# A change to a kernel

A Trainium2 kernel in Tile for eight cores. Each change is traced through the code before it is run; then its result is given, and at the end why.

## The inputs

From the reference program:

~~~python
D_MODEL = 1024
BATCH = 1
SEQ = 1024
DEPTH = 1
D_CONV = D_MODEL // 2
CONV_GROUPS = 8
CONV_WIDTH = 3
N_HEADS = 8
HEAD_DIM = 64
N_KV = 2
HPG = N_HEADS // N_KV
D_ATTN = N_HEADS * HEAD_DIM
D_MIX = D_CONV + D_ATTN
KV_DIM = N_KV * HEAD_DIM
CMP_LEN = 32
CMP_STRIDE = 16
CMP_HIDDEN = 2 * HEAD_DIM
SEL_LEN = 64
TOP_N = 16
WINDOW = 512
Q_BLOCK = 128
D_FF = -(-8 * D_MODEL // (3 * 256)) * 256
D_IN = 3 * D_CONV + D_ATTN + 6 * KV_DIM + 3 * N_HEADS
NEG = -1e30
FORCE = 1e9
kernel_name = "hybrid_conv_nsa_sandwich_adaln"
_drawn_inputs = setup_float32
def setup_float32(seed: int = 0) -> dict:
    key = jax.random.key(0)
    ks = jax.random.split(key, 24)
    f32 = jnp.float32
    L = DEPTH
    def nrm(k, shape, s):
        return jax.random.normal(k, shape, f32) * s
    def gain(k, shape):
        return 1.0 + 0.02 * jax.random.normal(k, shape, f32)
    return {
        "x": nrm(ks[0], (BATCH, SEQ, D_MODEL), 1.0),
        "c": nrm(ks[1], (BATCH, D_MODEL), 1.0),
        "w_mod": nrm(ks[2], (L, D_MODEL, 6 * D_MODEL), 0.5 * D_MODEL ** -0.5),
        "b_mod": nrm(ks[3], (L, 6 * D_MODEL), 0.01),
        "g_pre_mix": gain(ks[4], (L, D_MODEL)),
        "w_in": nrm(ks[5], (L, D_MODEL, D_IN), D_MODEL ** -0.5),
        "conv_w": nrm(ks[6], (L, CONV_WIDTH, D_CONV), CONV_WIDTH ** -0.5),
        "pos_cmp": nrm(ks[7], (L, CMP_LEN, HEAD_DIM), 0.1),
        "w_ck1": nrm(ks[8], (L, CMP_LEN, HEAD_DIM, CMP_HIDDEN), (CMP_LEN * HEAD_DIM) ** -0.5),
        "w_ck2": nrm(ks[9], (L, CMP_HIDDEN, HEAD_DIM), CMP_HIDDEN ** -0.5),
        "w_cv1": nrm(ks[10], (L, CMP_LEN, HEAD_DIM, CMP_HIDDEN), (CMP_LEN * HEAD_DIM) ** -0.5),
        "w_cv2": nrm(ks[11], (L, CMP_HIDDEN, HEAD_DIM), CMP_HIDDEN ** -0.5),
        "g_conv_out": gain(ks[12], (L, D_CONV)),
        "g_attn_out": gain(ks[13], (L, D_ATTN)),
        "w_out": nrm(ks[14], (L, D_MIX, D_MODEL), D_MIX ** -0.5),
        "g_post_mix": gain(ks[15], (L, D_MODEL)),
        "g_pre_ffn": gain(ks[16], (L, D_MODEL)),
        "w_gate": nrm(ks[17], (L, D_MODEL, D_FF), D_MODEL ** -0.5),
        "w_up": nrm(ks[18], (L, D_MODEL, D_FF), D_MODEL ** -0.5),
        "w_down": nrm(ks[19], (L, D_FF, D_MODEL), D_FF ** -0.5),
        "g_post_ffn": gain(ks[20], (L, D_MODEL)),
    }
def setup_float32(seed=0):
    import zlib
    import numpy as np
    out = dict(_drawn_inputs(seed))
    spreads = {}
    factors = {'b_mod': 3.569,
     'g_pre_mix': 6.708,
     'pos_cmp': 3.848,
     'g_conv_out': 28.447,
     'g_attn_out': 28.659,
     'g_post_mix': 8.0,
     'g_pre_ffn': 22.236,
     'g_post_ffn': 35.063}
    for name, (base, spread) in spreads.items():
        noise = np.random.default_rng([zlib.crc32(name.encode()), seed]).standard_normal(out[name].shape)
        drawn = base * np.exp(spread * noise) if base else spread * noise
        out[name] = __import__('jax').numpy.asarray(drawn.astype(out[name].dtype))
    for name, factor in factors.items():
        out[name] = (out[name] * factor).astype(out[name].dtype)
    return out
def setup_inputs():
    return {k: jnp.asarray(v).astype(jnp.bfloat16) for k, v in setup_float32(0).items()}
~~~

## The kernel

This version passes the check below.

~~~python
from contextlib import ExitStack
import numpy as np
from concourse import mybir
import concourse.bass as bass
from concourse.libnrt import PhysicalAddress, logical_to_physical_core_id, get_dma_mask_from_physical
RG = [list(range(8))]
ALL = ("core_a", "core_b", "hbm")
NEGV = -1e30
F32 = mybir.dt.float32
BF = mybir.dt.bfloat16
FP = mybir.dt.float16
AF = mybir.ActivationFunctionType
OP = mybir.AluOpType
AX = mybir.AxisListType
EPS = 1e-6
LNEXP = "natural_log_exp_and_others"
def input_shard_spec():
    return {
        "x": (None, ALL, None),
        "c": (None, ALL),
        "w_mod": (None, ALL, None),
        "w_gate": (None, None, "hbm"),
        "w_up": (None, None, "hbm"),
        "w_down": (None, "hbm", None),
    }
def _tables():
    i = np.arange(128)
    ce = 16 * np.arange(64) + 31
    aug = np.zeros((8, 7, 8, 3, 128), np.float32)
    augc = np.zeros((8, 7, 128), np.float32)
    a = np.arange(8)[:, None] * np.ones((1, 128))
    b = np.ones((8, 1)) * i[None, :]
    for h in range(8):
        sl = 2.0 ** -(h + 1)
        aug[h, 3, :, 0] = sl
        aug[h, 4, :, 0] = sl
        aug[h, 5, :, 0] = -sl * 128 * a
        aug[h, 6, :, 0] = -sl * b
        for s in (1, 2):
            aug[h, s - 1, :, s] = 1.0
            aug[h, 3, :, s] = 128 * a
            aug[h, 4, :, s] = b
            aug[h, 5, :, s] = 1.0
            aug[h, 6, :, s] = 1.0
        augc[h, 2, :63] = 1.0
        augc[h, 3, :63] = 128 * (ce[:63] // 128)
        augc[h, 4, :63] = ce[:63] % 128
        augc[h, 5, :63] = 1.0
        augc[h, 6, :63] = 1.0
    return np.concatenate([aug.reshape(8, 7, 3072), augc], axis=2).astype(np.float16)
def _targets(arm):
    me = int(arm) % 128
    r = arm.logical % 8
    base = arm.logical - r
    def to(d):
        ph = logical_to_physical_core_id(base + d, 0)
        mask = 0xFFFF if d == r else get_dma_mask_from_physical(me, ph)
        return PhysicalAddress.from_phys(ph).pnc, mask
    def back(d):
        ph = logical_to_physical_core_id(base + d, 0)
        return 0xFFFF if d == r else get_dma_mask_from_physical(ph, me)
    return r, to, back
def kernel(tc, ins, outs):
    nc = tc.nc
    PE, ACT, DVE, POOL, SP = nc.tensor, nc.scalar, nc.vector, nc.gpsimd, nc.sync
    out = outs[0]
    aug_d = nc.inline_tensor(_tables())
    def after(i, *deps):
        for d in deps:
            tc.add_manual_dep(i.ins, d.ins.name,
                              mybir.DependencyInfo(mybir.DependencyClass.Sync, mybir.DependencyReason.DATA),
                              reason="pacing of the weight loads")
    with ExitStack() as st:
        wp = st.enter_context(tc.sbuf_pool(name="wp", bufs=1))
        ap = st.enter_context(tc.sbuf_pool(name="ap", bufs=1))
        wk = st.enter_context(tc.sbuf_pool(name="wk", bufs=2))
        st.enter_context(tc.manual_schedule())
        banks = ExitStack()
        pool = {"ps": banks.enter_context(tc.psum_pool(name="ppA", bufs=8))}
        def ps(name, shape=(128, 512), dt=F32):
            return pool["ps"].tile(list(shape), dt, name=name, tag="ps")
        def ps2(name, tag):
            return pool["po"].tile([128, 8, 128], F32, name=name, tag=tag)
        def T(shape, dt, name, tag=None):
            return ap.tile(list(shape), dt, name=name, tag=tag or name)
        cT = T([128, 1], BF, "cT")
        SP.dma_start(out=cT[:], in_=ins["c"][0, :].rearrange("(p o) -> p o", o=1))
        wm1 = wp.tile([128, 2048], BF, name="wm1", tag="wm1")
        ACT.dma_start(out=wm1[:], in_=ins["w_mod"][0, :, 0:2048])
        ACT.preload_act_table_set(LNEXP)
        xin = T([128, 1024], BF, "xin")
        SP.dma_start(out=xin[:], in_=ins["x"][0, :, :])
        vecr = T([100, 128], BF, "vecr")
        def vload(eng, nm, r0, n):
            eng.dma_start(out=vecr[r0:r0 + n, :], in_=ins[nm][0, :].rearrange("(r p) -> r p", p=128))
        vload(SP, "b_mod", 0, 48)
        vload(SP, "g_pre_mix", 48, 8)
        win_v = ins["w_in"][0].rearrange("(k p) n -> p k n", p=128)
        w_q = wp.tile([128, 8, 512], BF, name="w_q", tag="wA")
        SP.dma_start(out=w_q[:, :, 0:256], in_=win_v[:, :, 1536:1792])
        def wload(name, lo, hi, tag, gate=None):
            t = wp.tile([128, 8, hi - lo], BF, name=name, tag=tag)
            i = SP.dma_start(out=t[:], in_=win_v[:, :, lo:hi])
            if gate is not None:
                after(i, gate)
            return t
        posr = T([32, 2, 64], BF, "posr")
        vecr2 = T([44, 128], BF, "vecr2")
        def vload2(eng, nm, r0, n):
            eng.dma_start(out=vecr2[r0:r0 + n, :], in_=ins[nm][0, :].rearrange("(r p) -> r p", p=128))
        ones = T([128, 128], BF, "ones")
        DVE.memset(ones[:], 1.0)
        epsc = T([128, 1], F32, "epsc")
        DVE.memset(epsc[:], EPS)
        onef = T([128, 1], F32, "onef")
        DVE.memset(onef[:], 1.0)
        zer = T([128, 512], BF, "zer")
        DVE.memset(zer[:], 0.0)
        identb = T([128, 128], BF, "identb")
        ident = identb[:]
        identf = T([128, 128], FP, "identf")
        def aff(dst, src, pattern, base, cm, op, fill):
            POOL.affine_select(dst, src, pattern, op, fill, base=base, channel_multiplier=cm)
        aff(ident, zer[:, 0:128], [[-1, 128]], 0, 1, OP.not_equal, 1.0)
        DVE.tensor_copy(identf[:], ident)
        def sigmoid(dst, src, scale=1.0):
            DVE.tensor_scalar(dst, src, scale, -80.0, OP.mult, OP.max)
            ACT.activation(dst, dst, AF.Exp, scale=-1.0)
            DVE.tensor_scalar(dst, dst, 1.0, None, OP.add)
            DVE.reciprocal(dst, dst)
        def rstd_of(ss, n, scale, name):
            r = wk.tile([128, n], F32, name="r_" + name)
            ACT.activation(r[:], ss, AF.Ln, scale=scale, bias=epsc[:])
            ACT.activation(r[:], r[:], AF.Exp, scale=-0.5)
            return r
        th = T([128, 1], F32, "th")
        sigmoid(th[:], cT[:])
        sT = T([128, 2], BF, "sT")
        DVE.tensor_tensor(th[:], th[:], cT[:], OP.mult)
        DVE.tensor_copy(sT[:, 0:1], th[:])
        DVE.tensor_tensor(sT[:, 1:2], th[:], sT[:, 0:1], OP.subtract)
        def mod_mm(w, n, name):
            p = ps("p" + name)
            for x in range(n):
                PE.matmul(p[:, 2 * x:2 * x + 2], w[:, x * 128:(x + 1) * 128], sT[:], start=True, stop=True)
            sm = T([128, n], F32, "sm" + name)
            i = DVE.tensor_reduce(sm[:], p[:, 0:2 * n].rearrange("p (n t) -> p n t", t=2), AX.X, OP.add)
            return sm, i
        def mod_gather(sm, n, name):
            sg = T([128, 8, n], F32, "sg" + name)
            with tc.collective(replica_groups=RG, shared_outs=[sg[:]], sems=1) as cc:
                (s,) = cc.sems
                inc = cc.remote_dma_broadcast_einops(sg[:], sm[:], remote_sem=s, repeat="R p f -> S p R f")
                cc.wait_inc(s, inc, acquire=[sg[:]])
            return sg
        def mod_sum(sg, n, name):
            mo = T([128, n], F32, "mo" + name)
            DVE.tensor_reduce(mo[:], sg[:].rearrange("p r f -> p f r"), AX.X, OP.add)
            return mo
        def warm(n, p=None):
            p = p or ps("warm")[:]
            for i in range(n):
                PE.matmul(p, zer[:, 0:128], zer[:], start=True, stop=True)
        warm(7)
        sm1, mm1i = mod_mm(wm1, 16, "m1")
        sg1 = mod_gather(sm1, 16, "m1")
        w_kv = wp.tile([128, 8, 792], BF, name="w_kv", tag="wE")
        after(SP.dma_start(out=w_q[:, :, 256:512], in_=win_v[:, :, 1792:2048]), mm1i)
        for lo, hi in ((256, 512), (512, 792), (0, 256)):
            SP.dma_start(out=w_kv[:, :, lo:hi], in_=win_v[:, :, 2048 + lo:2048 + hi])
        pid = SP.partition_id()
        recv = T([128, 8, 3, 128], FP, "recv")
        DVE.memset(recv[64:128], 0.0)
        SP.dma_start(out=recv[64:71].rearrange("p a b c -> p (a b c)"),
                     in_=aug_d[bass.ds(pid, 1), :, 0:3072].rearrange("a p f -> (a p) f"))
        kc = T([128, 128], FP, "kc")
        DVE.memset(kc[:], 0.0)
        SP.dma_start(out=kc[64:71, :], in_=aug_d[bass.ds(pid, 1), :, 3072:3200].rearrange("a p f -> (a p) f"))
        w1 = wp.tile([128, 32, 128], BF, name="w1", tag="w1")
        w1v = [ins[nm][0].rearrange("l d h -> d l h") for nm in ("w_ck1", "w_cv1")]
        SP.dma_start(out=w1[0:64, 0:16], in_=w1v[0][:, 0:16])
        w2 = T([128, 2, 64], BF, "w2")
        SP.dma_start(out=posr[:], in_=ins["pos_cmp"][0][:, None, :].broadcast_to([32, 2, 64]))
        SP.dma_start(out=vecr2[28:40, :], in_=ins["conv_w"][0].rearrange("w (r p) -> (w r) p", p=128))
        for nm, r0, n in (("g_pre_ffn", 0, 8), ("g_post_mix", 8, 8), ("g_post_ffn", 16, 8), ("g_conv_out", 24, 4), ("g_attn_out", 40, 4)):
            vload2(SP, nm, r0, n)
        pv = ps("pv", (128, 1024), BF)
        PE.transpose(pv[:, 0:56], vecr[0:56, :], ident[0:56, 0:56])
        vec = T([128, 56], F32, "vec")
        DVE.tensor_copy(vec[:], pv[:, 0:56])
        warm(4)
        junk = T([128, 1024], BF, "junk")
        ss0 = T([128, 1], F32, "ss0")
        ACT.activation(junk[:], xin[:], AF.Square, accum_out=ss0[:])
        rx = rstd_of(ss0[:], 1, 1.0 / 1024, "x")
        xn = T([128, 1024], FP, "xn")
        DVE.tensor_scalar(xn[:], xin[:], rx[:], None, OP.mult)
        def transpose8(src):
            pts = [ps("ptx", (128, 8, 128), FP), ps("ptx", (128, 8, 128), FP)]
            for i in range(8):
                PE.transpose(pts[i // 5][:, i % 5, :], src[:, i * 128:(i + 1) * 128], identf[:])
            return pts
        ssx = T([128, 1], F32, "ssx")
        DVE.tensor_scalar(ssx[:], ss0[:], 1.0 / 1024, EPS, OP.mult, OP.add)
        ptx = transpose8(xn)
        warm(3)
        mo1 = mod_sum(sg1, 16, "m1")
        mc1 = T([128, 16], F32, "mc1")
        DVE.tensor_tensor(mc1[:], mo1[:], vec[:, 0:16], OP.add)
        A1 = T([128, 8], F32, "A1")
        DVE.scalar_tensor_tensor(A1[:], mc1[:, 8:16], 1.0, vec[:, 48:56], OP.add, OP.mult)
        def evac_T(dst, pt, A, B):
            for i in range(8):
                if i < 5:
                    DVE.tensor_scalar(dst[:, i, :], pt[0][:, i, :], A[:, i:i + 1], B[:, i:i + 1], OP.mult, OP.add)
                else:
                    ACT.activation(dst[:, i, :], pt[1][:, i - 5, :], AF.Identity, scale=A[:, i:i + 1], bias=B[:, i:i + 1])
        hT = T([128, 8, 128], FP, "hT")
        evac_T(hT, ptx, A1, mc1[:, 0:8])
        t1 = T([64, 8, 3, 128], FP, "t1", "t1")
        t4 = T([128, 8, 128], FP, "t4", "t4")
        t2 = T([128, 8, 133], BF, "t2")
        masks = T([128, 4, 128], BF, "masks")
        m_diag, m_far, mT_diag, mT_far = [masks[:, i, :] for i in range(4)]
        aff(m_diag, zer[:, 0:128], [[-1, 128]], 0, 1, OP.is_ge, NEGV)
        aff(m_far, zer[:, 0:128], [[1, 128]], 0, -1, OP.is_gt, NEGV)
        aff(mT_diag, zer[:, 0:128], [[1, 128]], 0, -1, OP.is_ge, NEGV)
        aff(mT_far, zer[:, 0:128], [[-1, 128]], 0, 1, OP.is_gt, NEGV)
        cmq = T([128, 8, 64], BF, "cmq", "cmq")
        zer8 = T([128, 8, 128], BF, "zer8", "x2")
        POOL.memset(zer8[:], 0.0)
        aff(cmq[:], zer8[:, :, 0:64], [[128, 8], [-16, 64]], -31, 1, OP.is_ge, NEGV)
        cmT = T([128, 8, 128], BF, "cmT", "cmT")
        aff(cmT[:], zer8[:], [[128, 8], [1, 128]], -31, -16, OP.is_ge, NEGV)
        POOL.memset(cmT[:, 0, 0:31], 0.0)
        anyv = T([128, 1], F32, "anyv")
        aff(anyv[:], onef[:], [[1, 1]], -31, 1, OP.is_ge, 0.0)
        aff(cmq[:, 0, :], cmq[:, 0, :], [[0, 64]], -31, 1, OP.is_ge, 0.0)
        POOL.memset(t2[:, :, 64:65], 1.0)
        POOL.memset(t2[:, :, 129:130], 1.0)
        vcs = T([64, 65], BF, "vcs")
        POOL.memset(vcs[:, 64:65], 1.0)
        def proj(w, c0, dst):
            for k in range(8):
                PE.matmul(dst, w[:, k, c0:c0 + 128], hT[:, k, :], start=(k == 0), stop=(k == 7))
        for n in (0, 1):
            pq = ps("pq", (128, 4, 128))
            for i in (0, 1):
                proj(w_q, (2 * n + i) * 128, pq[:, i, :])
            for half in (0, 1):
                src, dst = pq[64 * half:64 * half + 64, 0:2, :], t1[:, 4 * n + half:4 * n + 4:2, 0, :]
                if n == 0:
                    ACT.mul(dst, src, 0.125)
                else:
                    DVE.tensor_scalar(dst, src, 0.125, None, OP.mult)
        gth = T([128, 24], F32, "gth")
        t1v = t1[:].rearrange("p (g n) b f -> p g n b f", g=2)
        pvs = [ps("pvs"), ps("pvw")]
        for b, c0, c1, n, eng in ((0, 256, 384, 128, DVE.tensor_copy), (1, 512, 640, 152, ACT.copy)):
            p = ps("pk")[:, 0:128]
            proj(w_kv, c0, p)
            eng(t1[:, 0, b + 1, :], p[0:64])
            eng(t1[:, 4, b + 1, :], p[64:128])
            DVE.tensor_copy(t1v[:, :, 1:4, b + 1, :], t1v[:, :, 0:1, b + 1, :].broadcast_to([64, 2, 3, 128]))
            for k in range(8):
                PE.matmul(pvs[b][:, 0:n], hT[:, k, :], w_kv[:, k, c1:c1 + n], start=(k == 0), stop=(k == 7))
            if b == 0:
                ACT.copy(t2[:, :, 0:64].rearrange("p (g n) f -> p g n f", g=2),
                         pvs[b][:, 0:128].rearrange("p (g f) -> p g f", g=2)[:, :, None, :].broadcast_to([128, 2, 4, 64]))
        sigmoid(gth[:], pvs[1][:, 128:152])
        ACT.copy(t2[:, :, 65:129].rearrange("p (g n) f -> p g n f", g=2),
                 pvs[1][:, 0:128].rearrange("p (g f) -> p g f", g=2)[:, :, None, :].broadcast_to([128, 2, 4, 64]))
        for b, c0, eng in ((0, 0, DVE.tensor_copy), (1, 128, ACT.copy)):
            p = ps("pk2")[:, 0:128]
            proj(w_kv, c0, p)
            eng(t4[64 * b:64 * b + 64, 0, :], p[0:64])
            eng(t4[64 * b:64 * b + 64, 4, :], p[64:128])
        t4v = t4[:].rearrange("p (g n) f -> p g n f", g=2)
        t4_last = DVE.tensor_copy(t4v[:, :, 1:4, :], t4v[:, :, 0:1, :].broadcast_to([128, 2, 3, 128]))
        t2_last = DVE.tensor_copy(t2[:, :, 130:133], gth[:].rearrange("p (h c) -> p h c", c=3))
        warm(4)
        after(SP.dma_start(out=w1[0:64, 16:32], in_=w1v[0][:, 16:32]), t4_last)
        after(SP.dma_start(out=w1[64:128], in_=w1v[1]), t2_last)
        SP.dma_start(out=w2[:, 0, :], in_=ins["w_ck2"][0])
        SP.dma_start(out=w2[:, 1, :], in_=ins["w_cv2"][0])
        kcv = T([128, 8, 128], FP, "kcv", "kcv")
        V = T([128, 8, 133], BF, "V")
        A2A = "R p S f -> S p R f"
        with tc.collective(replica_groups=RG, shared_outs=[recv[0:64], kcv[:], V[:]], sems=3) as cc:
            s1, s2, s3 = cc.sems
            i1 = cc.remote_dma_broadcast_einops(recv[0:64].rearrange("p a b c -> p a (b c)"),
                                                t1[:].rearrange("p a b c -> p a (b c)"), remote_sem=s1, rearrange=A2A)
            i2 = cc.remote_dma_broadcast_einops(kcv[:], t4[:], remote_sem=s2, rearrange=A2A)
            i3 = cc.remote_dma_broadcast_einops(V[:], t2[:], remote_sem=s3, rearrange=A2A)
            cc.wait_inc(s1, i1, acquire=[recv[0:64]])
            cc.wait_inc(s2, i2, acquire=[kcv[:]])
            cc.wait_inc(s3, i3, acquire=[V[:]])
        banks.close()
        pool["ps"] = banks.enter_context(tc.psum_pool(name="ppB", bufs=3))
        pool["po"] = po = banks.enter_context(tc.psum_pool(name="poB", bufs=1))
        nmall = T([128, 8, 4], FP, "nmall")
        def lo_of(b, j):
            return 0 if b == 1 else max(0, j - 4)
        def p1_mm(dst, j, b):
            qj = recv[:, j, 0, :]
            lo = lo_of(b, j)
            n = j + 1 - lo
            first = None
            for c0 in range(0, n, 4):
                c1 = min(c0 + 4, n)
                mks = [(i, m_diag if lo + i == j else m_far) for i in range(c0, c1)
                       if lo + i == j or (b == 2 and lo + i == j - 4)]
                mm = PE.matmul(dst[:, c0:c1, :], qj, recv[:, lo + c0:lo + c1, b, :], start=True, stop=not mks)
                first = first or mm
                for x, (i, mk) in enumerate(mks):
                    PE.matmul(dst[:, i, :], ident, mk, start=False, stop=(x == len(mks) - 1))
            return first
        def p1_qk(j, b):
            n = j + 1 - lo_of(b, j)
            dst = ps2(f"s1{b}", "s1a" if b == 1 else "s1b")
            first = p1_mm(dst, j, b)
            DVE.tensor_reduce(nmall[:, j, b - 1:b], dst[:, 0:n, :].rearrange("p a b -> p (a b)"), AX.X, OP.max, negate=True)
            return first
        def p1_lo(j):
            dst = ps2("s1l", "s1a")
            for b in (1, 2):
                p1_mm(dst[:, 4 * b - 4:4 * b, :], j, b)
            DVE.tensor_reduce(nmall[:, j, 0:2], dst[:].rearrange("p (b a) f -> p b (a f)", b=2)[:, :, 0:(j + 1) * 128],
                              AX.X, OP.max, negate=True)
        def p1_c4(j0):
            pc_ = ps("s1c", (128, 4, 128))
            for x in range(4):
                PE.matmul(pc_[:, x, 0:63], recv[:, j0 + x, 0, :], kc[:, 0:63], start=True, stop=False)
                PE.matmul(pc_[:, x, 0:63], ident, cmq[:, j0 + x, 0:63], start=False, stop=True)
            DVE.tensor_reduce(nmall[:, j0:j0 + 4, 2], pc_[:, :, 0:63], AX.X, OP.max, negate=True)
        def put_pair(p):
            pn = ps("pn", (128, 8, 128), FP)
            for x in (0, 1):
                PE.transpose(pn[0:3, x, :], nmall[:, 2 * p + x, 0:3], identf[:])
            DVE.tensor_copy(recv[64:67, 2 * p:2 * p + 2, 0, :], pn[0:3, 0:2, :])
        def put_m(j, n=3):
            pn = ps("pn", (128, 1024), FP)
            PE.transpose(pn[0:n, 0:128], nmall[:, j, 0:n], identf[:])
            DVE.tensor_copy(recv[64:64 + n, j, 0, :], pn[0:n, 0:128])
        Yf = T([128, 8, 64], F32, "Yf")
        ysend = T([128, 8, 64], BF, "ysend")
        units = []
        for p in (3, 2, 1, 0):
            tiles = [(j, b, i) for j in (2 * p + 1, 2 * p) for b in (1, 2) for i in range(lo_of(b, j), j + 1)]
            tiles += [(2 * p + 1, 0, 0), (2 * p, 0, 0)]
            units += [(p, x, tiles[x:x + 4], x + 4 >= len(tiles)) for x in range(0, len(tiles), 4)]
        es, os_ = {}, {}
        def score(g):
            p_ = ps("s2", (128, 4, 128))
            e = wk.tile([128, 4, 128], BF, name="e", bufs=4)
            u = units[g][2]
            if g < 2:
                PE.matmul(p_[:], zer[:, 0:128], zer[:].rearrange("p (a b) -> p a b", a=4), start=True, stop=True)
            for x, (j, b, i) in enumerate(u):
                if b == 0:
                    lhsT, mk = kc[:], cmT[:, j, :]
                else:
                    lhsT = recv[:, i, b, :]
                    mk = mT_diag if i == j else (mT_far if b == 2 and i == j - 4 else None)
                PE.matmul(p_[:, x, :], lhsT, recv[:, j, 0, :], start=True, stop=(mk is None))
                if mk is not None:
                    PE.matmul(p_[:, x, :], ident, mk, start=False, stop=True)
            ACT.activation(e[:, 0:len(u), :], p_[:, 0:len(u), :], AF.Exp)
            es[g] = e
        gt = T([128, 8, 3], F32, "gt")
        def sums(g):
            p, x0, u, last = units[g]
            if x0 == 0:
                os_[p] = po.tile([128, 2, 3, 65], F32, name="o", tag="o" if p else "s1a")
            o = os_[p]
            for x, (j, b, i) in enumerate(u):
                if b == 0:
                    PE.matmul(o[:, j - 2 * p, 0, :], es[g][0:63, x, :], vcs[0:63, :], start=True, stop=True)
                else:
                    PE.matmul(o[:, j - 2 * p, b, :], es[g][:, x, :], V[:, i, 65 * b - 65:65 * b], start=(i == lo_of(b, j)),
                              stop=(i == j))
            if last:
                if p:
                    osb = wk.tile([128, 2, 3, 65], F32, name="osb")
                    ACT.copy(osb[:], o[:])
                    o = osb
                scale = ynorm(4, 8, POOL) if p == 1 else None
                combine(p, o)
                if scale:
                    scale()
        def combine(p, o):
            eng = POOL if p else DVE
            js = slice(2 * p, 2 * p + 2)
            co = wk.tile([128, 2, 3], F32, name="co")
            ow = wk.tile([128, 2, 3, 64], F32, name="ow")
            DVE.reciprocal(co[:], o[:, :, :, 64])
            (eng if p > 1 else DVE).tensor_tensor(co[:], co[:], gt[:, js, :], OP.mult)
            for e, x0, x1_ in ([(POOL, 0, 1), (DVE, 1, 2)] if p == 1 else [(eng, 0, 2)]):
                e.tensor_tensor(ow[:, x0:x1_], o[:, x0:x1_, :, 0:64],
                                co[:, x0:x1_, :, None].broadcast_to([128, x1_ - x0, 3, 64]), OP.mult)
            eng.tensor_tensor(Yf[:, js, :], ow[:, :, 0, :], ow[:, :, 1, :], OP.add)
            eng.tensor_tensor(Yf[:, js, :], Yf[:, js, :], ow[:, :, 2, :], OP.add)
            if p > 1:
                eng.tensor_tensor(sqj[:, js, :], Yf[:, js, :], Yf[:, js, :], OP.mult)
            for j in (2 * p, 2 * p + 1):
                if p == 1:
                    ACT.activation(sqj[:, j, :], Yf[:, j, :], AF.Square, accum_out=ssy[:, j:j + 1])
                elif p == 0:
                    DVE.scalar_tensor_tensor(sqj[:, j, :], Yf[:, j, :], 1.0, Yf[:, j, :], OP.mult, OP.mult,
                                             accum_out=ssy[:, j:j + 1])
        ssy = T([128, 8], F32, "ssy")
        sqj = T([128, 8, 64], F32, "sqj")
        def ynorm(lo, hi, eng):
            n = hi - lo
            if lo:
                DVE.tensor_reduce(ssy[:, lo:hi], sqj[:, lo:hi, :], AX.X, OP.add)
            r = rstd_of(ssy[:, lo:hi], n, 1.0 / 64, f"a{lo}")
            return lambda: eng.tensor_tensor(ysend[:, lo:hi, :], Yf[:, lo:hi, :], r[:, :, None].broadcast_to([128, n, 64]), OP.mult)
        first_qk = p1_qk(7, 1)
        p1_qk(7, 2)
        warm(3)
        u = T([128, 2, 64], F32, "cu")
        u2 = T([128, 2, 64], F32, "cu2")
        u3 = T([128, 2, 64], F32, "cu3")
        hcm = T([128, 2, 64], FP, "hcm")
        kp = []
        posT = T([128, 32], BF, "posT")
        vc2 = T([128, 44], F32, "vc2")
        cdiag = T([128, 12, 128], BF, "cdiag")
        def consts():
            pv2 = ps("pv2", (128, 1024), BF)
            PE.transpose(pv2[:, 0:32], posr[:].rearrange("p a b -> p (a b)"), ident[0:32, 0:32])
            PE.transpose(pv2[:, 32:76], vecr2[:], ident[0:44, 0:44])
            DVE.tensor_copy(posT[:], pv2[:, 0:32])
            DVE.tensor_copy(vc2[:], pv2[:, 32:76])
            for h in (0, 1):
                kt = T([128, 64, 16], FP, f"kp{h}")
                POOL.tensor_tensor(kt[:], kcv[:].rearrange("p r (c l) -> p (r c) l", l=16),
                                   posT[:, None, 16 * h:16 * h + 16].broadcast_to([128, 64, 16]), OP.add)
                kp.append(kt[:].rearrange("p c l -> p (c l)"))
            for i in range(12):
                POOL.tensor_scalar(cdiag[:, i, :], ident, vc2[:, 28 + i:29 + i], None, OP.mult)
        def cmp_mm():
            ph = [ps("phk"), ps("phv")]
            half = [slice(0, 64), slice(64, 128)]
            for l in range(32):
                for b in (0, 1):
                    PE.matmul(ph[b][:, 0:63], w1[half[b], l, :], kp[l // 16][half[b], l:l + 16 * 62 + 1:16],
                              start=(l == 0), stop=(l == 31))
            C = 2 * 0.7978845608028654
            vb, wb = u2[:, :, 0:63], u3[:, :, 0:63]
            for b in (0, 1):
                DVE.tensor_scalar(u2[:, b, 0:63], ph[b][:, 0:63], -7.4, None, OP.max)
            for b in (0, 1):
                ACT.copy(u[:, b, 0:63], ph[b][:, 0:63])
            DVE.scalar_tensor_tensor(wb, vb, 0.044715 * C, vb, OP.mult, OP.mult)
            DVE.scalar_tensor_tensor(vb, wb, C, vb, OP.add, OP.mult)
        def cmp_act():
            vb = u2[:, :, 0:63]
            ACT.activation(vb, vb, AF.Exp, scale=-1.0)
            ACT.activation(vb, vb, AF.Ln, bias=onef[:])
            ACT.activation(vb, vb, AF.Exp, scale=-1.0)
        def cmp_out():
            DVE.tensor_tensor(hcm[:, :, 0:63], u2[:, :, 0:63], u[:, :, 0:63], OP.mult)
            pkc = ps("pkc")
            PE.matmul(pkc[0:64, 0:63], w2[:, 0, :], hcm[:, 0, 0:63], start=True, stop=True)
            PE.matmul(pkc[0:63, 64:128], hcm[:, 1, 0:63], w2[:, 1, :], start=True, stop=True)
            DVE.tensor_copy(kc[0:64, 0:63], pkc[0:64, 0:63])
            DVE.tensor_copy(vcs[0:63, 0:64], pkc[0:63, 64:128])
        w_c = wload("w_c", 512, 1024, "wB", gate=first_qk)
        wm2 = wp.tile([128, 4096], BF, name="wm2", tag="wm2")
        SP.dma_start(out=wm2[:], in_=ins["w_mod"][0, :, 2048:6144])
        w_v = wload("w_v", 1024, 1536, "wC")
        w_b = wload("w_b", 0, 512, "wD")
        w_o = []
        for i in range(2):
            t = wp.tile([128, 4, 1024], BF, name=f"w_o{i}", tag=f"w_o{i}")
            SP.dma_start(out=t[:], in_=ins["w_out"][0, i * 512:(i + 1) * 512, :].rearrange("(k p) n -> p k n", p=128))
            w_o.append(t)
        z = T([128, 4, 130], BF, "z")
        cs = T([128, 4, 128], BF, "cs")
        bs = T([128, 4, 128], BF, "bs")
        yc = T([128, 4, 128], F32, "yc")
        ycq = T([128, 4, 128], BF, "ycq")
        yT = T([128, 8, 128], BF, "yT")
        mh = T([128, 32], F32, "mh")
        zs = T([128, 8], BF, "zs")
        def fill_mod():
            p = ps("pm2")
            for i in range(32):
                PE.matmul(p[:, 2 * i:2 * i + 2], wm2[:, i * 128:(i + 1) * 128], sT[:], start=True, stop=True)
            DVE.tensor_reduce(mh[:], p[:, 0:64].rearrange("p (n t) -> p n t", t=2), AX.X, OP.add)
        pcc = []
        def fill_c(i):
            if i == 0:
                pcc.append(ps("pc", (128, 4, 128)))
            proj(w_c, i * 128, pcc[0][:, i, :])
            if i == 3:
                ACT.copy(cs[:], pcc[0][:])
        pvv = []
        def fill_v(i):
            if i == 0:
                pvv.append(ps2("pvv", "s1b")[:, 0:4, :])
            proj(w_v, i * 128, pvv[0][:, i, :])
            if i == 3:
                DVE.tensor_tensor(z[:, :, 2:130], cs[:], pvv[0], OP.mult)
                DVE.tensor_copy(zs[:].rearrange("p (a b) -> p a b", a=4), z[:, :, 128:130])
        pbb = []
        def fill_b(i):
            if i == 0:
                pbb.append(ps2("pbb", "s1b")[:, 0:4, :])
            proj(w_b, i * 128, pbb[0][:, i, :])
        mg = T([128, 8, 32], F32, "mg")
        zh = T([128, 9, 8], BF, "zh")
        POOL.memset(zh[:, 0, :], 0.0)
        pidp = POOL.partition_id()
        pidv = DVE.partition_id()
        def gather(dst, src):
            with tc.collective(replica_groups=RG, shared_outs=[dst], sems=1) as cc:
                (s,) = cc.sems
                inc = cc.remote_dma_broadcast_einops(dst, src, remote_sem=s, repeat="R p f -> S p R f")
                cc.wait_inc(s, inc, acquire=[dst])
        mc2 = T([128, 32], F32, "mc2")
        A2 = T([128, 8], F32, "A2")
        gcs = T([128, 16], BF, "gcs")
        G = []
        def make_g():
            DVE.tensor_reduce(mc2[:], mg[:].rearrange("p r f -> p f r"), AX.X, OP.add)
            DVE.tensor_tensor(mc2[:], mc2[:], vec[:, 16:48], OP.add)
            DVE.scalar_tensor_tensor(A2[:], mc2[:, 16:24], 1.0, vc2[:, 0:8], OP.add, OP.mult)
            for n, (m0, v0) in enumerate(((0, 8), (24, 16))):
                DVE.tensor_tensor(gcs[:, 8 * n:8 * n + 8], mc2[:, m0:m0 + 8], vc2[:, v0:v0 + 8], OP.mult)
        def mm_G(n, hf):
            pg = ps("pg")
            for i in range(4):
                c = 8 * n + 4 * hf + i
                PE.matmul(pg[:, i * 128:(i + 1) * 128], gcs[:, c:c + 1].broadcast_to([128, 128]), ident, start=True, stop=True)
            return pg
        def make_G(n, hf, pg=None):
            if hf == 0:
                G.append(T([128, 1024], BF, f"G{n}"))
            ACT.copy(G[n][:, hf * 512:(hf + 1) * 512], (pg or mm_G(n, hf))[:])
        consts()
        p1_qk(6, 1)
        put_m(7, 2)
        p1_qk(6, 2)
        DVE.tensor_copy(gt[:], V[:, :, 130:133])
        DVE.tensor_tensor(gt[:, 0, 0:1], gt[:, 0, 0:1], anyv[:], OP.mult)
        FG = [(0, 4), (4, 4), (8, 3)]
        gv = ins["w_gate"][0].rearrange("(k p) n -> p k n", p=128)
        uv = ins["w_up"][0].rearrange("(k p) n -> p k n", p=128)
        dv = ins["w_down"][0].rearrange("(t p) d -> p t d", p=128)
        w_g, w_u, w_d = [], [], []
        def load_gu(i, up, gate=None):
            f0, n = FG[i]
            t = wp.tile([128, 8, n * 128], BF, name=f"w{'gu'[up]}{i}", tag="wE" if i == 1 and not up else f"w{'gu'[up]}{i}")
            d = SP.dma_start(out=t[:], in_=(gv, uv)[up][:, :, f0 * 128:(f0 + n) * 128])
            if gate is not None:
                after(d, gate)
            (w_g, w_u)[up].append(t)
        def halo():
            gather(zh[:, 1:9, :], zs[:])
            got = POOL.tensor_copy(z[:, :, 0:2], zh[:, bass.ds(pidp, 1), :].rearrange("p o (a b) -> p (o a) b", a=4))
            load_gu(0, 0, got)
        def conv_a():
            pz = ps("pz", (128, 4, 128))
            for i in range(4):
                for w in range(3):
                    PE.matmul(pz[:, i, :], cdiag[:, 4 * w + i, :], z[:, i, w:w + 128], start=(w == 0), stop=(w == 2))
            DVE.tensor_tensor(yc[:], pz[:], bs[:], OP.mult)
            DVE.tensor_tensor(ycq[:], yc[:], yc[:], OP.mult)
        def conv_b():
            pcs = ps("pcs")
            for i in range(4):
                PE.matmul(pcs[:, 0:128], ones[:], ycq[:, i, :], start=(i == 0), stop=(i == 3))
            rc = rstd_of(pcs[:, 0:128], 128, 1.0 / 512, "c")
            rcs.append(rc)
        rcs = []
        def conv_c():
            for i in range(4):
                DVE.scalar_tensor_tensor(yT[:, i, :], yc[:, i, :], vc2[:, 24 + i:25 + i], rcs[0][:], OP.mult, OP.mult)
        work = {3: [],
                2: [lambda: p1_lo(3), fill_mod, lambda: p1_lo(2), lambda: fill_v(0), lambda: put_pair(1),
                    lambda: (fill_v(1), gather(mg[:], mh[:]))],
                1: [lambda: p1_lo(1), lambda: fill_v(2), lambda: p1_lo(0), lambda: fill_v(3), lambda: put_pair(0), halo],
                0: [make_g, lambda: fill_b(0), lambda: fill_b(1)]}
        early = [[lambda: p1_qk(5, 1)],
                 [lambda: p1_qk(5, 2)],
                 [lambda: put_m(6, 2), lambda: p1_qk(4, 1)],
                 [cmp_mm],
                 [cmp_act, lambda: p1_qk(4, 2), lambda: fill_c(0)],
                 [lambda: fill_c(1), cmp_out, lambda: fill_c(2), lambda: p1_c4(4), lambda: fill_c(3),
                  lambda: put_pair(3), lambda: put_pair(2)],
                 [lambda: p1_c4(0)]]
        LAG = 2
        todo = []
        for g in range(len(units) + LAG):
            if g < len(units):
                p, x0, _, last = units[g]
                if x0 == 0:
                    left = sum(1 for v in units if v[0] == p)
                    todo += work[p]
                score(g)
                if p == 3:
                    for f in early[g]:
                        f()
                n = -(-len(todo) // left)
                left -= 1
                for _ in range(n):
                    todo.pop(0)()
            if g >= LAG:
                sums(g - LAG)
        for i in (2, 3):
            fill_b(i)
        ynorm(0, 4, DVE)()
        ACT.copy(bs[:], pbb[0])
        yr = T([128, 8, 64], BF, "yr", "cmq")
        with tc.collective(replica_groups=RG, shared_outs=[yr[:]], sems=1) as cc:
            (s,) = cc.sems
            inc = cc.remote_dma_broadcast_einops(yr[:], ysend[:], remote_sem=s, rearrange=A2A)
            cc.wait_inc(s, inc, acquire=[yr[:]])
        conv_a()
        warm2 = po.tile([128, 512], F32, name="warm2", tag="o")
        warm(9, warm2[:])
        warm(5, warm2[:])
        conv_b()
        banks.close()
        pool["ps"] = banks.enter_context(tc.psum_pool(name="ppC", bufs=8))
        pa = [ps("pa", (128, 8, 128), BF), ps("pa", (128, 8, 128), BF)]
        yrf = yr[:].rearrange("p h d -> p (h d)")
        for i in range(4):
            first_y = PE.transpose(pa[i % 2][:, i, :], yrf[:, i * 128:(i + 1) * 128], ident)
        for i in range(4):
            if i % 2:
                ACT.activation(yT[:, 4 + i, :], pa[1][:, i, :], AF.Identity, scale=vc2[:, 40 + i:41 + i])
            else:
                DVE.tensor_scalar(yT[:, 4 + i, :], pa[0][:, i, :], vc2[:, 40 + i:41 + i], None, OP.mult)
        conv_c()
        make_G(0, 0)
        make_G(0, 1)
        QC = [slice(0, 320), slice(320, 640), slice(640, 896), slice(896, 1024)]
        pym = [ps("pym")[:, 0:q.stop - q.start] for q in QC]
        def out_proj(n, h):
            for k in range(4 * h, 4 * h + 4):
                PE.matmul(pym[n], yT[:, k, :], w_o[h][:, k % 4, QC[n]], start=(k == 4), stop=(k == 3))
        for n, h in ((0, 1), (1, 1), (0, 0), (1, 0), (2, 1), (2, 0), (3, 1), (3, 0)):
            out_proj(n, h)
        load_gu(0, 1, first_y)
        load_gu(1, 0)
        load_gu(1, 1)
        OG = [slice(0, 384), slice(384, 1024)]
        def post(pys, g, base, dst):
            ss = wk.tile([128, 2], F32, name="ss2")
            sb = wk.tile([128, 1], F32, name="sb")
            t = T([128, 1024], F32, "pt", "pt")
            for hf, p in enumerate(pys):
                sl = slice(hf * 512, hf * 512 + 512)
                ACT.activation(junk[:, sl], p, AF.Square, accum_out=ss[:, hf:hf + 1])
                if hf == 0:
                    DVE.tensor_scalar(sb[:], ss[:, 0:1], 1.0 / 1024, EPS, OP.mult, OP.add)
                else:
                    r = wk.tile([128, 1], F32, name="r_p")
                    ACT.activation(r[:], ss[:, 1:2], AF.Ln, scale=1.0 / 1024, bias=sb[:])
                    ACT.activation(r[:], r[:], AF.Exp, scale=-0.5)
                DVE.tensor_tensor(t[:, sl], p, g[:, sl], OP.mult)
            for sl in OG:
                DVE.scalar_tensor_tensor(dst[:, sl], t[:, sl], r[:], base[:, sl], OP.mult, OP.add)
        jnk2 = T([128, 1024], BF, "jnk2", "x2")
        ss2 = T([128, 4], F32, "ss2m")
        sxt = T([128, 4], F32, "sxt")
        stt = T([128, 4], F32, "stt")
        sm2 = T([128, 2], F32, "sm2")
        rr = T([128, 2], F32, "rr")
        D = T([128, 2, 128], BF, "D")
        tb = T([128, 1024], BF, "tb", "pt")
        def sq_t(n):
            ACT.activation(junk[:, QC[n]], tb[:, QC[n]], AF.Square, scale=1.0 / 32, accum_out=stt[:, n:n + 1])
        for n, (p, q) in enumerate(zip(pym, QC)):
            DVE.tensor_tensor(tb[:, q], p, G[0][:, q], OP.mult)
            ACT.activation(junk[:, q], p, AF.Square, scale=1.0 / 32, accum_out=ss2[:, n:n + 1])
            DVE.scalar_tensor_tensor(jnk2[:, q], tb[:, q], 2.0 / 1024, xin[:, q], OP.mult, OP.mult, accum_out=sxt[:, n:n + 1])
            if n < 2:
                sq_t(n)
        sq_t(2)
        s1_ = T([128, 2], F32, "s1m")
        DVE.tensor_reduce(s1_[:, 0:1], ss2[:, 0:3], AX.X, OP.add)
        DVE.tensor_scalar(s1_[:, 1:2], s1_[:, 0:1], EPS, None, OP.add)
        r1 = wk.tile([128, 1], F32, name="r1")
        ACT.activation(r1[:], ss2[:, 3:4], AF.Ln, bias=s1_[:, 1:2])
        ACT.activation(r1[:], r1[:], AF.Exp, scale=-0.5)
        DVE.scalar_tensor_tensor(jnk2[:, q], tb[:, q], 1.0 / 1024, tb[:, q], OP.mult, OP.mult, accum_out=stt[:, 3:4])
        DVE.tensor_tensor(rr[:, 0:1], s1_[:, 1:2], ss2[:, 3:4], OP.add)
        DVE.tensor_reduce(sm2[:, 0:1], sxt[:], AX.X, OP.add)
        DVE.reciprocal(rr[:, 1:2], rr[:, 0:1])
        DVE.tensor_reduce(sm2[:, 1:2], stt[:], AX.X, OP.add)
        DVE.scalar_tensor_tensor(rr[:, 0:1], sm2[:, 1:2], rr[:, 1:2], ssx[:], OP.mult, OP.add)
        rx2 = wk.tile([128, 1], F32, name="rx2")
        ACT.activation(rx2[:], sm2[:, 0:1], AF.Ln, scale=r1[:], bias=rr[:, 0:1])
        ACT.activation(rx2[:], rx2[:], AF.Exp, scale=-0.5)
        DVE.tensor_scalar(D[:, 0, :], ident, r1[:], rx2[:], OP.mult, OP.mult)
        ACT.mul(D[:, 1, :], ident, rx2[:])
        pg1 = [mm_G(1, hf) for hf in (0, 1)]
        warm(9)
        h2 = T([128, 2, 8, 128], FP, "h2", "recv")
        for blocks, dve in (((0, 1), True), ((2, 3), False), ((4, 5), True), ((6,), True), ((7,), False)):
            p = ps("pt2", (128, 4, 128))
            for x, i in enumerate(blocks):
                PE.matmul(p[:, x, :], tb[:, i * 128:(i + 1) * 128], D[:, 0, :], start=True, stop=False)
                PE.matmul(p[:, x, :], xin[:, i * 128:(i + 1) * 128], D[:, 1, :], start=False, stop=True)
            for x, i in enumerate(blocks):
                if dve:
                    DVE.tensor_scalar(h2[:, 0, i, :], p[:, x, :], A2[:, i:i + 1], mc2[:, 8 + i:9 + i], OP.mult, OP.add)
                else:
                    ACT.activation(h2[:, 0, i, :], p[:, x, :], AF.Identity, scale=A2[:, i:i + 1], bias=mc2[:, 8 + i:9 + i])
        x1 = T([128, 1024], F32, "x1")
        for hf in (0, 1):
            sl = slice(512 * hf, 512 * hf + 512)
            DVE.scalar_tensor_tensor(x1[:, sl], tb[:, sl], r1[:], xin[:, sl], OP.mult, OP.add)
        for hf in (0, 1):
            make_G(1, hf, pg1[hf])
        def pair_arms():
            for arm in tc.SwitchCoreId([mybir.EngineType.Pool], n=128):
                r, to, back = _targets(arm)
                yield arm, r, to, back
        with tc.collective(replica_groups=RG, shared_outs=[h2[:, 1]], sems=1, stream="h2") as cc:
            (s,) = cc.sems
            for arm, r, to, back in pair_arms():
                pnc, mask = to(r ^ 1)
                cc.remote_dma_fused([bass.RemoteDMATransfer(
                    dma_engine_mask=mask, src=bass.Src(h2[:, 0]),
                    dst=bass.Dst(h2[:, 1], rid=arm.pa.rid, pnc=pnc, write_sem=s.sem))])
                cc.wait_inc(s, bin(back(r ^ 1)).count("1"), acquire=[h2[:, 1]])
        ACT.preload_act_table_set("silu_and_others")
        fT = T([128, 11, 2, 128], BF, "fT", "t1")
        par = pidv % 2
        ffirst = []
        ogs = []
        def ffn_mm(p, w, ts, b):
            for x, t in enumerate(ts):
                wt, c = w[t // 4], (t % 4) * 128
                for k in range(8):
                    if b is None:
                        PE.matmul(p[:, x, :, :], wt[:, k, c:c + 128], h2[:, :, k, :], start=(k == 0), stop=(k == 7))
                    else:
                        PE.matmul(p[:, x, b, :], wt[:, k, c:c + 128], h2[:, b, k, :], start=(k == 0), stop=(k == 7))
        first = {}
        def ffn_tiles(ts):
            n = len(ts)
            if ts[0] == 0:
                for t0 in (0, 2):
                    first[t0] = [ps("fg", (128, 2, 2, 128)), ps("fu", (128, 2, 2, 128))]
                for x in (0, 1):
                    for k in range(8):
                        for t0 in (0, 2):
                            for w, p in zip((w_g, w_u), first[t0]):
                                t = t0 + x
                                mm = PE.matmul(p[:, x, 0, :], w[t // 4][:, k, (t % 4) * 128:(t % 4) * 128 + 128], h2[:, 0, k, :],
                                               start=(k == 0), stop=(k == 7))
                    ffirst.append(mm)
            pg, pu = first.get(ts[0]) or [ps("fg", (128, 2, 2, 128)), ps("fu", (128, 2, 2, 128))]
            for w, p in ((w_g, pg), (w_u, pu)):
                ffn_mm(p, w, ts, 1 if ts[0] < 4 else None)
            sg = wk.tile([128, 2, 2, 128], F32, name="sg")
            ACT.activation(sg[:, 0:n], pg[:, 0:n], AF.Silu)
            t0 = ts[0]
            for b in (0, 1):
                slot = par if b == 0 else 1 - par
                DVE.tensor_tensor(fT[:, t0:t0 + n, bass.ds(slot, 1), :].rearrange("p t o q -> p t (o q)"),
                                  sg[:, 0:n, b, :], pu[:, 0:n, b, :], OP.mult)
        for t in range(0, 10, 2):
            ffn_tiles([t, t + 1])
            if t in (2, 4):
                og = wp.tile([128, 4, 1024], BF, name=f"og{t}", tag=("wA", "wB")[t // 4])
                DVE.memset(og[:], 0.0)
                ogs.append(og)
            if t == 0:
                load_gu(2, 0, ffirst[0])
                load_gu(2, 1)
                for (f0, n), tag in zip(FG, ("wC", "wD", "w1")):
                    td = wp.tile([128, n, 1024], BF, name=f"wd{f0}", tag=tag)
                    after(SP.dma_start(out=td[:], in_=dv[:, f0:f0 + n, :]), ffirst[0])
                    for i in range(n):
                        w_d.append(td[:, i, :])
        ffn_tiles([10])
        ACT.preload_act_table_set(LNEXP)
        ov = out[0].rearrange("(r p) f -> p r f", p=128)
        fsd, frd, xod = {}, {}, {}
        def down_start(b):
            fsd[b] = T([128, 1024], BF, f"fsend{b}", ("kcv", "xn")[b])
            frd[b] = T([128, 1024], BF, f"frecv{b}", ("t4", "t2")[b])
            (POOL if b else DVE).memset(frd[b][:], 0.0)
        def down(b, hf, between=None):
            if (b, hf) == (1, 1):
                for qd in (2, 3):
                    pd = ps("pdq")[:, 0:256]
                    sl = slice(qd * 256, (qd + 1) * 256)
                    for t in range(11):
                        PE.matmul(pd, fT[:, t, b, :], w_d[t][:, sl], start=(t == 0), stop=(t == 10))
                    if qd == 2:
                        between()
                    ACT.copy(fsd[b][:, sl], pd)
                return
            pd = ps(f"pd{b}{hf}")
            sl = slice(hf * 512, (hf + 1) * 512)
            for t in range(11):
                PE.matmul(pd[:], fT[:, t, b, :], w_d[t][:, sl], start=(t == 0), stop=(t == 10))
                if t == 7 and between:
                    between()
            (ACT.copy if hf else DVE.tensor_copy)(fsd[b][:, sl], pd[:])
        pq = {}
        def add_partials(b, hf):
            pq[b, hf] = ps("pq4")[:]
            for src in (fsd, frd):
                PE.matmul(pq[b, hf], ident, src[b][:, hf * 512:hf * 512 + 512], start=(src is fsd), stop=(src is frd))
        def finish(b):
            xo = xod[b] = T([128, 1024], BF, f"xo{b}", ("x2", "yc")[b])
            post([pq[b, hf] for hf in (0, 1)], G[1], x1, xo)
        def exchange(fb, halves, ob, stream):
            fsl = slice(512 * halves[0], 512 * halves[-1] + 512) if halves else None
            ends = ([frd[fb][:, fsl]] if halves else []) + ([ogs[ob][:]] if ob is not None else [])
            with tc.collective(replica_groups=RG, shared_outs=ends, sems=3, stream=stream) as cc:
                for arm, r, to, back in pair_arms():
                    sent = False
                    def send(src, dst, d, sem):
                        pnc, mask = to(d)
                        cc.remote_dma_fused([bass.RemoteDMATransfer(
                            dma_engine_mask=mask, src=bass.Src(src),
                            dst=bass.Dst(dst, rid=arm.pa.rid, pnc=pnc, write_sem=sem.sem))])
                    if ob is not None and r % 2 == ob:
                        sent = True
                        for hf in (0, 1):
                            send(xod[ob][:, OG[hf]], ogs[ob][:, r // 2, OG[hf]], 0, cc.sems[hf])
                    if halves and r % 2 != fb:
                        sent = True
                        send(fsd[fb][:, fsl], frd[fb][:, fsl], r ^ 1, cc.sems[2])
                    if not sent:
                        cc.wait_entry_barrier(synchronizes=[])
                    if ob is not None and r == 0:
                        for hf in (0, 1):
                            cc.wait_inc(cc.sems[hf], sum(bin(back(d)).count("1") for d in range(ob, 8, 2)),
                                        acquire=[ogs[ob][:, :, OG[hf]]])
                    if halves and r % 2 == fb:
                        cc.wait_inc(cc.sems[2], bin(back(r ^ 1)).count("1"), acquire=[frd[fb][:, fsl]])
            if ob is not None:
                for hf in (0, 1):
                    for i in (0, 1):
                        SP.dma_start(out=ov[:, 4 * i + ob:4 * i + ob + 3:2, OG[hf]], in_=ogs[ob][:, 2 * i:2 * i + 2, OG[hf]])
        down_start(0)
        down(0, 0)
        down(0, 1)
        exchange(0, (0, 1), None, "fr0")
        down_start(1)
        down(1, 0, lambda: add_partials(0, 0))
        exchange(1, (0,), None, "fr1")
        add_partials(0, 1)
        finish(0)
        down(1, 1, lambda: add_partials(1, 0))
        exchange(1, (1,), 0, "fr2")
        add_partials(1, 1)
        finish(1)
        exchange(None, (), 1, "og1")
        banks.close()
~~~

## The check

Each version is built for the chip and then run in the instruction-level simulator with its race detector on. The run must end, and the outputs must be finite and agree with the reference within bounds. A version can fail by a data race, a semaphore race, a deadlock, NaN or inf, wrong values, a read of memory that it has not written, or a refusal by the build. The simulator fills memory that was never written with NaN and refuses most reads of bytes that still belong to an earlier tile. Tile gives a tile its slot at its first write; tiles of one tag take their slots in the order in which the code first writes them, while other ready work may be reordered; a deadlock over slots is found when the kernel is built.

## Change 1, to the kernel above

~~~diff
--- before.py
+++ after.py
@@ -224,8 +224,9 @@
         m_diag, m_far, mT_diag, mT_far = [masks[:, i, :] for i in range(4)]
         aff(m_diag, zer[:, 0:128], [[-1, 128]], 0, 1, OP.is_ge, NEGV)
         aff(m_far, zer[:, 0:128], [[1, 128]], 0, -1, OP.is_gt, NEGV)
-        aff(mT_diag, zer[:, 0:128], [[1, 128]], 0, -1, OP.is_ge, NEGV)
-        aff(mT_far, zer[:, 0:128], [[-1, 128]], 0, 1, OP.is_gt, NEGV)
+        POOL.memset(masks[:, 2:4, :], 1.0)
+        aff(mT_diag, mT_diag, [[1, 128]], 0, -1, OP.is_ge, 0.0)
+        aff(mT_far, mT_far, [[-1, 128]], 0, 1, OP.is_gt, 0.0)
         cmq = T([128, 8, 64], BF, "cmq", "cmq")
         zer8 = T([128, 8, 128], BF, "zer8", "x2")
         POOL.memset(zer8[:], 0.0)
@@ -361,11 +362,15 @@
                     lhsT, mk = kc[:], cmT[:, j, :]
                 else:
                     lhsT = recv[:, i, b, :]
-                    mk = mT_diag if i == j else (mT_far if b == 2 and i == j - 4 else None)
+                    mk = None
                 PE.matmul(p_[:, x, :], lhsT, recv[:, j, 0, :], start=True, stop=(mk is None))
                 if mk is not None:
                     PE.matmul(p_[:, x, :], ident, mk, start=False, stop=True)
             ACT.activation(e[:, 0:len(u), :], p_[:, 0:len(u), :], AF.Exp)
+            for x, (j, b, i) in enumerate(u):
+                mk = None if b == 0 else (mT_diag if i == j else (mT_far if b == 2 and i == j - 4 else None))
+                if mk is not None:
+                    DVE.scalar_tensor_tensor(e[:, x, :], e[:, x, :], 1e30, mk, OP.min, OP.mult)
             es[g] = e
         gt = T([128, 8, 3], F32, "gt")
         def sums(g):
@@ -583,7 +588,7 @@
                 2: [lambda: p1_lo(3), fill_mod, lambda: p1_lo(2), lambda: fill_v(0), lambda: put_pair(1),
                     lambda: (fill_v(1), gather(mg[:], mh[:]))],
                 1: [lambda: p1_lo(1), lambda: fill_v(2), lambda: p1_lo(0), lambda: fill_v(3), lambda: put_pair(0), halo],
-                0: [make_g, lambda: fill_b(0), lambda: fill_b(1)]}
+                0: [make_g]}
         early = [[lambda: p1_qk(5, 1)],
                  [lambda: p1_qk(5, 2)],
                  [lambda: put_m(6, 2), lambda: p1_qk(4, 1)],
@@ -610,7 +615,7 @@
                     todo.pop(0)()
             if g >= LAG:
                 sums(g - LAG)
-        for i in (2, 3):
+        for i in range(4):
             fill_b(i)
         ynorm(0, 4, DVE)()
         ACT.copy(bs[:], pbb[0])
@@ -621,7 +626,7 @@
             cc.wait_inc(s, inc, acquire=[yr[:]])
         conv_a()
         warm2 = po.tile([128, 512], F32, name="warm2", tag="o")
-        warm(9, warm2[:])
+        warm(5, warm2[:])
         warm(5, warm2[:])
         conv_b()
         banks.close()
~~~

### Trace

1. The hunks, in order.
   - Hunk 1: `masks[:, 2:4, :]` (BF16, SBUF) becomes 1.0/0.0 instead of 0/NEGV, by a POOL memset and two in-place `aff` calls.
   - Hunk 2: `score` drops the additive mask matmul for b = 1, 2. A DVE `scalar_tensor_tensor` (min 1e30, then times mask) is added on `e[:, x, :]` after the Exp.
   - Hunk 3: `work[0]` loses `fill_b(0)` and `fill_b(1)`.
   - Hunk 4: all four `fill_b` calls run after the unit loop (`pbb`, tag `s1b`).
   - Hunk 5: one `warm` goes from 9 matmuls to 5 in `warm2`.

2. Masks. `POOL.memset(masks[:, 2:4, :], 1.0)` writes both slices before either `aff` reads them. `mT_diag` keeps 1 where f - p >= 0 (query f at or after key p) and fills 0 elsewhere. `mT_far` keeps 1 where p - f > 0. The polarity is that of the old NEGV masks. Could one Q7 core read partitions another core wrote? Each call works on the same partitions in and out, so each core handles its own 16. No other reader of slices 2 and 3 exists: `p1_mm` reads `m_diag` and `m_far`, which remain additive. Closed.

3. PSUM groups in `score`. With `mk = None`, each tile is one matmul with `start=True, stop=True`. For b = 0, `mk = cmT[:, j, :]`, so the start matmul on slice x is followed by its accumulation before the next slice starts. A later start clears bank bits but no data (the Trainium skill's PSUM page), and a finished slice is not added to again. No partial sum is lost.

4. The new DVE operation. Operands are `e` and `mk`, BF16, SBUF, [128, 128], both from partition 0, so the two inputs share a start quadrant. The scalar is an immediate. A PSUM operand is absent. Legal. It reads only slices x < len(u), which `ACT.activation(e[:, 0:len(u), :], ...)` wrote. `sums(g - LAG)` reads `e` later, with Tile ordering ACT write, DVE rewrite, PE read. With `bufs=4` and LAG 2, tile g+4 takes the slot after `sums(g)` in program order.

5. Does the DVE wait close a cycle? DVE at unit g waits for Exp(g), which waits for the score matmuls, which wait for `put_m`/`put_pair` copies issued earlier on DVE. For g = 0 the needed row is j = 7, written by `put_m(7, 2)` before the loop. `p_` has three slots, released by Exp, which does not wait for this DVE operation. All edges point backwards in program order. No deadlock.

6. What enters Exp at masked positions now? `nmall` comes from `p1_mm`, which still applies `m_diag` and `m_far`, so the subtracted maximum covers allowed keys only. Allowed entries come out at about 1 or less. Forbidden entries previously got -1e30; now they hold raw score minus the allowed maximum, which may be positive.

7. How positive? `g_pre_mix` has factor 6.708, and `hT` is normalised x times `A1` plus a shift, so entries of `hT` are about 6.7 to 7 in spread. `w_in` has spread 1024^-0.5, so q and k entries are also about 7. There is no q or k normalisation; q is scaled by 0.125. A score over 64 dimensions has spread about 7 * 7 * 8 / 8 = 49. Query 0 of j = 0 allows only key 0, so a forbidden key differs from the maximum by spread about 69, plus the ALiBi part sl * (k - q), up to 0.5 * 127 = 63 for head 0. FP32 and BF16 overflow above about exp(88.7). A difference above 88.7 is about 1.3 spreads, near one key in ten even without the positive bias. Row 0 alone has 127 forbidden keys, and rows 1, 2, 3 and on behave alike, on each of eight heads.

8. A middle unit: p = 3, j = 7, b = 1, i = 7, the last tile of the second unit. The maximum over up to 1024 allowed keys is higher, so overflow is rarer. For head 0 the slope lowers old keys and raises future ones, so an overflow can occur there as well. The last pair, p = 0, holds the tiles of step 7, in which overflow is practically certain. The far mask at i = j - 4 drops keys with a more negative bias against a maximum over 512 keys; overflow there is unlikely.

9. Does the min rescue it? `e` is BF16, which has no more range than FP32. The Exp writes +inf to `e` in SBUF. The DVE operation reads inf, min with 1e30 gives 1e30, and times 0 gives 0. Times 1 applies only to allowed entries, at about 1. So the value that `sums` reads is finite and correct, and neither NaN nor wrong values follow from the arithmetic. The inf does stand in `e` between the ACT write and the DVE rewrite. The Trainium skill lists exp of +inf as +inf, and does not say what the simulator does with an infinite intermediate.

10. Is an infinite intermediate a failure? The check names "NaN or inf" among the failures, and class E includes one met "on the way". Two existing clamps bear on it. `sigmoid` holds its input at -80 although 1/(1 + inf) would be 0. `cmp_mm` clamps at -7.4 before an Exp, Ln, Exp chain that ends at 0 anyway. Both keep Exp finite, the first where the final value would not need it, which fits a run that refuses inf in Exp's result. The new min comes after the Exp's write, so it cannot prevent that write.

11. `work[0] = [make_g]`: at the first p = 0 unit len(todo) is 1, so n = 1 and `make_g` runs there; later n = 0. `mg` was gathered during p = 2. The lists of other pairs are unchanged.

12. `fill_b(0..3)` after the loop: `pbb` takes tag `s1b` at its first write. The preceding `s1b` tenant is `pvv`, last read by DVE in `fill_v(3)` in p = 1. `bs` is copied from `pbb[0]` after all four projections and before `conv_a` reads it. `o` for p = 0 has tag `s1a`, a separate slot. Each of the four slices is a complete group. Closed.

13. `warm(5, warm2[:])` writes the same bank with fewer matmuls; `warm2` has no reader and `conv_b` does not depend on it. Only timing changes.

14. Weighing. Masks, PSUM groups, slots and moved projections all close. The one exposed place is the unmasked Exp of forbidden keys, which writes +inf on any schedule because it depends on data only. Downstream the value is repaired, so a pass is possible if only outputs are inspected. Given a check that counts inf on the way, the forecast is that the Exp's result in `e` is refused as non-finite.

Verdict before the run: it produces NaN or inf (chance of passing: 37 in 100).

### Result

The version produced NaN or inf.

~~~text
concourse.bass_interp.WorkerFailure: Worker process crashed during simulation: 1 (exit code 1), 2 (exit code 1), 3 (exit code 1), 4 (exit code 1), 5 (exit code 1), 6 (exit code 1), 7 (exit code 1), 8 (exit code 1)
Worker 1 raised bass_rust.NonfiniteError: dt.float32@s2_526_set:[[512, 128], [1, 512]]_acted has 4 nonfinite elements, 0.006103515625%
(The other workers' errors are in this exception's `raised`, and on stderr.)
~~~

## Trying a fix

Steps 7, 10 and 14 found it: the four nonfinite values in `s2_526`, 4 of 128 x 512, fit unmasked forbidden scores in `p_` taken through Exp. The message names float32, not BF16 `e`. A cap must precede Exp on both masked tile kinds; the later `min` cannot.

~~~diff
--- before.py
+++ after.py
@@ -367,4 +367,7 @@
                 if mk is not None:
                     PE.matmul(p_[:, x, :], ident, mk, start=False, stop=True)
+            for x, (j, b, i) in enumerate(u):
+                if b and (i == j or (b == 2 and i == j - 4)):
+                    DVE.tensor_scalar(p_[:, x, :], p_[:, x, :], 80.0, None, OP.min)
             ACT.activation(e[:, 0:len(u), :], p_[:, 0:len(u), :], AF.Exp)
             for x, (j, b, i) in enumerate(u):
~~~

Exp(80) is about 5.5e34, finite in FP32 and BF16, and the mask turns it into 0. Allowed scores lie near or below 0, so the cap leaves them alone. The cap adds a DVE access to PSUM between the matmuls and Exp, in FP32 and on one PSUM input; its waits point backwards in program order. No space is added. A fault hidden behind the stopped run remains the main risk. Chance of passing: 90 in 100.

The patched version passed the check.

The run confirms that `p_` capped at 80 keeps Exp finite and that the outputs agree; the patched version was not run on a chip. The patch cures the fault and keeps the whole change. It gives up a direct step from the matmuls to Exp: on masked tiles Exp now waits for DVE. "A cap must precede Exp" is too strong: an additive mask there also serves. An overflow on `mT_far` tiles was not shown. `OP.min` with 1e30 is now redundant.

## Why change 1 failed

The rule, that a nonfinite activation result stops the run, comes from the message: the result is refused before any later operation can repair it. Before the change, the NEGV fills of `mT_diag` and `mT_far`, added by the `ident` matmul, put forbidden scores near -1e30, which Exp turns into 0.

On a chip an infinite `e` would meet min with 1e30 and then a factor 0, giving 0 before `sums` reads it; only the checker objects.

The trace in hindsight. The forecast was right. Steps 6, 7, 9 and 10 decided it. Step 7's "near one key in ten" is a rough estimate for the earliest queries; which unit the refused tile belongs to is not shown. Step 10 cites a "class E" and the words "on the way", which the printed check does not contain. It rested on a guess about infinite intermediates, which the result settles. Step 14 places the refusal in `e`, while the message names a float32 result. The moved `fill_b` calls and the shorter `warm` also stand in the patched version, which passed.

To carry over. When a mask moves from before an Exp to after it while the subtracted maximum still covers allowed entries only, check whether a forbidden score can exceed that maximum by about 88; a clamp on the Exp's output comes too late for this check.
